# A change to a kernel

A Trainium2 kernel in raw Bass. Each change is traced through the code before it is run; then its result is given, and at the end why.

## The inputs

From the reference program:

~~~python
D_MODEL = 1024
BATCH = 1
SEQ = 256
DEPTH = 2
CHUNK = 64
D_PLE = 256
N_EVEN = (DEPTH + 1) // 2
N_ODD = DEPTH // 2
D_FF = 2816
A_HEADS = 8
A_KV_HEADS = 2
A_GROUP = A_HEADS // A_KV_HEADS
A_HEAD_DIM = 64
A_WIDTH = A_HEADS * A_HEAD_DIM
A_KV_WIDTH = A_KV_HEADS * A_HEAD_DIM
A_WINDOW = 128
A_PREV_CHUNKS = A_WINDOW // CHUNK
B_WIDTH = 512
B_BLOCKS = 8
B_BLOCK = B_WIDTH // B_BLOCKS
B_CONV = 4
RG_C = 8.0
AB_PROJ = A_WIDTH + 2 * A_KV_WIDTH + 2 * B_WIDTH
C_HEADS = 8
C_HEAD_DIM = 128
C_WIDTH = C_HEADS * C_HEAD_DIM
C_CONV = 4
C_PROJ = 4 * C_WIDTH + 2 * C_HEADS
DN_ALPHA = (2.0 * DEPTH) ** 0.25
DN_BETA = (8.0 * DEPTH) ** -0.25
LN_EPS = 1e-5
NORM_EPS = 1e-6
NEG = -1e30
GRID_W = 64
CTX_LEN = 256
HEAD_DIM = 64
A_GROUP_2 = A_HEADS // A_KV_HEADS
B_HEADS = 8
NA_ROWS = 8
NA_COLS = 16
Q_BLOCK = 128
ROPE_THETA = 10000.0
MLA_HEADS = 16
MLA_Q_LORA = 768
MLA_KV_LORA = 256
MLA_NOPE_DIM = 64
MLA_ROPE_DIM = 32
MLA_V_DIM = 64
CONV_WIDTH = 3
N_MOD = 6
EPS = 1e-6
def setup_inputs(seed=0):
    out = dict(first_inputs(seed))
    for name, value in second_inputs(seed + 1).items():
        if name != "x":
            out[name + "_2"] = value
    return out
def setup_inputs(seed=0):
    import zlib
    import numpy as np
    out = dict(_drawn_inputs(seed))
    spreads = {}
    factors = {'ple_bg': 8.0,
     'a_sinks': 8.0,
     'b_conv_b': 5.25,
     'b_ba': 8.0,
     'b_bx': 8.0,
     'c_norm_g': 8.0,
     'ctx_2': 5.83,
     'l0_q_gain_2': 8.0,
     'l0_k_gain_2': 8.0,
     'l0_rpb_2': 27.446,
     'l0_ln1_b_2': 2.795,
     'l0_conv_b_2': 8.0,
     'l0_ln2_b_2': 2.795,
     'l1_cq_gain_2': 8.0,
     'l1_ckv_gain_2': 8.0,
     'l1_w_uq_2': 5.629,
     'l1_ln1_b_2': 2.929,
     'l1_conv_b_2': 36.611,
     'l1_ln2_b_2': 2.867}
    for name, (base, spread) in spreads.items():
        noise = np.random.default_rng([zlib.crc32(name.encode()), seed]).standard_normal(out[name].shape)
        drawn = base * np.exp(spread * noise) if base else spread * noise
        out[name] = jnp.asarray(drawn.astype(out[name].dtype))
    for name, factor in factors.items():
        out[name] = (out[name] * factor).astype(out[name].dtype)
    return out
~~~

## The kernel

This version passes the check below. Parts that the changes do not touch are left out, as marked.

~~~python
from contextlib import ExitStack
import numpy as np
import concourse.bass as bass
from concourse import mybir
F32 = mybir.dt.float32
F32R = mybir.dt.float32r
ACT = mybir.ActivationFunctionType
ALU = mybir.AluOpType
AX = mybir.AxisListType
P = 128
D = 1024
KC = D // P
T = 256
F = 2816
NT = F // P
NPAIR = NT // 2
# ... lines 17 to 24 left out
STREAM = [
    ("ffn1_0", 3 * NPAIR), ("ab_in", 7), ("alibi", 2), ("ab_out", 4), ("ffn2_0", 3 * NPAIR),
    ("ple_p_0", 1), ("ple_g_0", 4),
    ("ffn1_1", 3 * NPAIR), ("c_g", 1), ("c_k", 4), ("c_v", 4), ("c_q", 4), ("c_z", 4), ("c_out", 4), ("ffn2_1", 3 * NPAIR),
    ("ple_p_1", 1), ("ple_g_1", 4),
    ("ada_0", 24), ("ada_1", 24), ("l0_in", 9), ("rpb", 2), ("l0_out", 4),
    ("l0_ffn", 2 * NPAIR + 12), ("l1_in", 5), ("l1_uq", 6), ("l1_ukv", 2), ("l1_out", 4), ("l1_ffn", 3 * NPAIR),
]
ROW = {}
_n = 0
for _name, _count in STREAM:
    ROW[_name] = _n
# ... lines 37 to 53 left out
CONSTS = [("ident", 128), ("mean", 128), ("ones", 128), ("mean64", 128), ("rot", 128),
          ("cosA", T), ("sinA", T), ("cosM", T), ("sinM", T),
          ("after", 128), ("upto", 128), ("upto64", 64), ("minus16", 64), ("in32", 64), ("in64", 64), ("ident64", 64),
          ("sum4", 32)]
CCOL = {}
_n = 0
for _name, _count in CONSTS:
    CCOL[_name] = _n
# ... lines 62 to 74 stand in the diff
       "l1_in": {0: 2, 1: 2, 2: 2, 3: 2, 4: 1}, "l1_uq": dict.fromkeys(range(6), 2), "l1_ukv": {0: 8, 1: 8},
       "l1_out": dict.fromkeys(range(4), 2)}
SPLIT = {"ab_in": [0, 1, 2, 3, 4, 5], "ab_out": [0, 1, 2, 3], "ple_g_0": [0, 1, 2, 3], "ple_g_1": [0, 1, 2, 3],
         **{name: [0, 1, 2, 3] for name in ("c_k", "c_v", "c_q", "c_z", "c_out")}}
LOADS = []
FREED = []
FIRST = {}
AT = {}
ADA_AT = []
ADA_BANK = ([0, 1, 2, 3, 5] + [6, 7, 3] + [6, 7, 6, 7, 6] + [6, 7, 3] + [6, 7, 6, 7, 6] + [6, 7, 3] + [3] * 16
            + [6, 7, 3] + [6, 7, 6, 7, 6])
TILES = []
TAKEN = []
TILE0 = {}
# ... lines 89 to 104 stand in the diff
            t0, load = len(TILES), n0
            for k in range(NPAIR):
                slots = [load, load + 1]
                LOADS.extend(ROW[name] + 2 * k + j for j in range(2))
                FREED.extend(("wl", t0 + 5 * k + 3 + j) for j in range(2))
                load += 2
                if k % 2 == 0:
                    LOADS.append(ROW[name] + 2 * NPAIR + k // 2)
                    FREED.append(("wl", t0 + 5 * min(k + 1, NPAIR - 1) + 5))
                    down = load
                    load += 1
                for half in range(2):
                    for j in range(2):
                        TILES.append((slots[j], False, half))
                        TAKEN.append(("gu", NT * ffn + 2 * k + half + 1))
                proj += 1
                TILES.append((down, True, k % 2))
                TAKEN.append(("pj", proj))
            for j in range(2):
                for k in range(NPAIR):
                    if k % 2 == 0:
                        LOADS.append(ROW[name] + 2 * NPAIR + 6 + k // 2)
                        FREED.append(("wl", t0 + (5 + j) * NPAIR + min(k + 1, NPAIR - 1) + 1))
                        down = load
                        load += 1
                    proj += 1
                    TILES.append((down, True, k % 2))
                    TAKEN.append(("pj", proj))
            assert load == len(LOADS) == n0 + count
# ... lines 134 to 147 stand in the diff
        if j0 == 0:
            FIRST[name] = n0
            TILE0[name], RAW0[name] = len(TILES), raw
        for j in range(j0, j0 + count):
            AT[name, j] = n0 + j - j0
            LOADS.append(ROW[name] + j)
            if j in SPLIT.get(name, ()):
                for half in range(2):
                    proj += 1
                    TILES.append((AT[name, j], name == "ab_out", half))
                    TAKEN.append(("pj", proj))
                FREED.append(("wl", len(TILES)))
            elif name in ("alibi", "rpb"):
                FREED.append(("scored", 2 * (j + 1) if name == "alibi" else 12 + 4 * (j + 1)))
            else:
# ... lines 163 to 170 stand in the diff
LNS = ["ffn1_0", "ab", "ffn2_0", "ffn1_1", "c", "ffn2_1", "l0_1x", "l0_1c", "l0_2x", "l0_2c", "l1_1", "l1_2"]
Z0 = {"ffn1_0": 0, "ab": 8, "ffn2_0": 16, "ffn1_1": 24, "c": 32, "ffn2_1": 40, "l0_1x": 48, "l0_1c": 56, "l0_2": 64,
      "l1_1": 80, "l1_2": 88}
# ... lines 174 to 179 left out
LN_COLS = ["l0_1", "l0_2", "l1_1"]
X_MADE = ["ffn1_0", "ffn2_0", "ffn1_1", "ffn2_1", "l1_2"]
LN_AB = {"ffn2_0": ("ab", 2), "ffn2_1": ("c", 10)}
X_AFTER = {"ffn1_0": "ab", "ab": "ffn2_0", "ffn2_0": "ple0", "ffn1_1": "c", "c": "ffn2_1", "ffn2_1": "ple1",
           "l0_1x": "l0_x", "l0_1c": "l0_c", "l1_1": "l1"}
FFN_LN = {"ffn1_0": "ffn1_0", "ffn2_0": "ffn2_0", "ffn1_1": "ffn1_1", "ffn2_1": "ffn2_1", "l1": "l1_2"}
ZIN = {k: i + 1 for i, k in enumerate(["ffn1_0", "ab", "ffn2_0", "ffn1_1", "c", "ffn2_1", "even", "l0_x", "l0_c",
                                       "odd", "l1"])}
XSPLITS = ["ffn1_0", "ab", "ab2", "ffn2_0", "ple0", "ffn1_1", "c", "c2", "ffn2_1", "ple1", "l0_x", "l0_c", "l1"]
ATT = [("ab", 8), ("e", 32), ("f", 16), ("m", 32)]
ATT0 = {"ab": 0, "e": 4, "f": 20, "m": 28}
# ... lines 191 to 201 left out
def build_program(nc, wstream, params, consts, xin, cin, pin, wab, out):
    with ExitStack() as top:
# ... lines 204 to 221 left out
        XH = put("XH", [8192])
        X, H = put("X", [2, KC, T], over=("XH", 0)), put("H", [2, KC, T], over=("XH", 16384))
        xc = put("xc", [2, KC, 2, T], F32R, ("XH", 0))
        xc_whole = put("xc_whole", [2, KC, 2, T], over=("XH", 0))
        Z = put("Z", [2, KC, T])
        big = put("big", [17408])
        wh = put("wh", [NB, KC, P], F32R, ("big", 0))
        wl = put("wl", [NB, KC, P], F32R, ("big", 24576))
# ... lines 230 to 288 left out
        signal = {"wl": low_part, "pj": proj_done, "gu": gate_up_done, "dn": down_done, "ada": ada_done,
                  "raw": raw_done, "scored": scored}
# ... lines 291 to 302 left out
        def tile_of(i):
            n, down, half = TILES[i]
            if down:
                return slot(n).rearrange("p (j c m) -> p j c m", j=2, m=P)[:, half, :, :]
# ... lines 307 to 310 left out
        def act_high(i):
            act.wait_ge(*loaded(TILES[i][0]))
            if PREV[i] is not None:
                name, value = TAKEN[PREV[i]]
                act.wait_ge(signal[name], value)
            act.activation(parts_of(i)[0], tile_of(i), ACT.Copy).then_inc(high_part, 1)
        def dve_low(i):
            hi, lo = parts_of(i)
            dve.wait_ge(high_part, i + 1)
            dve.tensor_tensor(lo, tile_of(i), hi.bitcast(F32), ALU.subtract).then_inc(low_part, 1)
        def act_xhigh(src):
            for c in range(0, KC, 2):
                act.activation(xs[:, c:c + 2, 0, :], src[:, c:c + 2, :], ACT.Copy).then_inc(x_high, 1)
# ... lines 324 to 359 left out
        ada = {"mm": 0, "copied": 0}
        def pe_ada(n):
            for _ in range(n):
# ... lines 363 to 367 left out
                if c == 0:
                    pe.wait_ge(*loaded(ADA_AT[a]))
# ... lines 370 to 415 left out
        def ln_half(name):
            return LN_HALF.get(name, 0)
        def ln_banks(name):
            return LN_BANKS.get(name, (4, 5))
# ... lines 420 to 464 left out
        def dve_pair(name, q, count=None):
            j = ln_half(name)
            dve.wait_ge(z_done, Z0[name] + 2 * q + 2 if count is None else count)
# ... lines 468 to 509 left out
        def dve_x(name):
            dve.wait_ge(z_gained, 8 * LNS.index(name) + 8)
            for c in range(KC):
                dve.tensor_scalar(X[:, 0, c, :], Z[:, 0, c, :], pcol(LN_GB[name][1], c), None, ALU.add).then_inc(x_done, 1)
# ... lines 514 to 525 left out
        def dve_layer_norm(name, ahead=()):
            for t in ahead[0:1]:
# ... lines 528 to 532 left out
            for t in ahead[1:2]:
# ... lines 534 to 539 left out
            if name in X_AFTER:
                dve_modulated_low(name, 1)
            dve_scaled(name, 3)
# ... lines 543 to 564 stand in the diff
            dve_gained(name, 1)
            dve_gained(name, 2)
            dve_low_of_gained(name, 1)
# ... lines 568 to 575 stand in the diff
            dve_scaled(name, 1)
            dve_scaled(name, 2)
            dve_modulated_low(name, 1)
            dve_scaled(name, 3)
            dve_modulated_low(name, 2)
            dve_modulated_low(name, 3)
# ... lines 582 to 597 left out
        def act_x_high(name, c):
# ... lines 599 to 601 left out
            else:
                g, b = ln_cols(name, c)
                act.wait_ge(z_normed, 4 * LN_LATE.index(name) + c // 2 + 1)
# ... lines 605 to 617 stand in the diff
            act_ada(ada_mms)
        def act_moments(name):
            for q in range(4):
# ... lines 621 to 625 left out
        def act_scale(name, halves=slice(0, 1)):
            if name in X_AFTER.values():
                act.wait_ge(x_high, x_parts(name) + 4)
            act.activation(Z[:, halves, :, :], X[:, halves, :, :], ACT.Copy, scale=ALPHA).then_inc(z_scaled, 1)
# ... lines 630 to 660 left out
        def pe_ffn(f, name):
            i0 = TILE0[name]
            def three(out, wi, x_hi, x_lo, c, start):
                w = BUF[wi]
                pe.matmul(out, wh[:, w, c, :], x_hi, start=start, stop=False, skip_group_check=True)
                pe.matmul(out, wl[:, w, c, :], x_hi, start=False, stop=False, skip_group_check=True)
# ... lines 667 to 694 left out
            pe.wait_ge(ada_copied, ada["mm"] // KC)
            down(0)
            for t in range(2, NT):
# ... lines 698 to 704 stand in the diff
            if src is not None:
                act_xhigh(src)
            def hidden(t):
                n, k, gate = NT * f + t, t % 4, ps[:, 4 + t % 4, 0:T]
                act.wait_ge(gate_up_done, n + 1)
                if conv is None:
                    act.activation(sg[:, k, :], gate, ACT.Silu).then_inc(silu_done, 1)
                else:
                    v = NT * (f - 4) + t
                    act.activation(cg[:, k, :], gate, ACT.Identity, scale=pcol(f"l{conv}_cw", NT + t),
                                   bias=pcol(f"l{conv}_cb", t)).then_inc(conv_mid, 1)
                    act.wait_ge(conv_side, 2 * v + 2)
                    act.activation(sg[:, k, :], cg[:, k, :], ACT.Silu).then_inc(silu_done, 1)
                act.wait_ge(hidden_done, n + 1)
                act.activation(hh[:, t % 2, :], hT[:, k, :], ACT.Copy).then_inc(hidden_high, 1)
            act_ada(copies)
            for i in range(ahead, 5):
                act_high(i0 + i)
            hidden(0)
            if name == "l1":
                act_residual("l1_1")
            else:
                if src is None:
                    act_residual_of_gained(name)
                else:
                    act_scale(name)
            act_high(i0 + 5)
            for t in range(1, NT):
# ... lines 733 to 742 stand in the diff
            def hidden(t):
                n, k = NT * f + t, t % 4
                gate, up = ps[:, 4 + k, 0:T], ps[:, 4 + k, T:2 * T]
                if conv is not None:
                    v = NT * (f - 4) + t
                    dve.wait_ge(conv_mid, v + 1)
                    dve.scalar_tensor_tensor(cg[:, k, 1:T], gate[:, 0:T - 1], pcol(f"l{conv}_cw", t), cg[:, k, 1:T],
                                             ALU.mult, ALU.add).then_inc(conv_side, 1)
                    dve.wait_ge(conv_side, 2 * v + 1)
                    dve.scalar_tensor_tensor(cg[:, k, 0:T - 1], gate[:, 1:T], pcol(f"l{conv}_cw", 2 * NT + t),
                                             cg[:, k, 0:T - 1], ALU.mult, ALU.add).then_inc(conv_side, 1)
                dve.wait_ge(silu_done, n + 1)
                dve.tensor_tensor(hT[:, k, :], sg[:, k, :], up, ALU.mult).then_inc(hidden_done, 1)
                dve.wait_ge(hidden_high, n + 1)
                dve.tensor_tensor(hl[:, t % 2, :], hT[:, k, :], hh[:, t % 2, :].bitcast(F32),
                                  ALU.subtract).then_inc(hidden_low, 1)
            for i in range(ahead, 5):
                dve_low(i0 + i)
            hidden(0)
            dve_low(i0 + 5)
            for t in range(1, NT):
# ... lines 764 to 769 stand in the diff
            dve.wait_ge(z_scaled, ZIN[name])
            for c in range(KC):
                if c % 2 == 0:
                    dve.wait_ge(*((down_bank, 3 * min(f, 4) + c // 2 + 1) if c < 6 else
                                  (down_done, NT * (min(f, 4) + 1))))
                y, z = ps[:, c // 2, (c % 2) * T:(c % 2 + 1) * T], Z[:, 0, c, :]
                dve.scalar_tensor_tensor(z, y, coef(c), z, ALU.mult, ALU.add).then_inc(z_done, 1)
                if c % 2 and name in FFN_LN:
                    dve_pair(FFN_LN[name], c // 2)
        def pe_raw_tiles(section, first, n_tiles, kc, rhs, N, bank, per_slot=2, M=P):
            for t in range(n_tiles):
                n = AT[section, first + t // per_slot]
# ... lines 782 to 796 left out
        def dve_softplus(use, src, sign, dst, tmp, tmp2):
            vdone(dve.tensor_scalar(dst, src, sign, None, ALU.mult))
# ... lines 799 to 845 left out
        def dve_attention(A, beside=()):
            n, G, base = A["n"], A["G"], ATT0[A["name"]]
            K = 1024 // G
            for i in range(n + 3):
                if i < n:
# ... lines 851 to 853 left out
                    top_ = dve.tensor_reduce(nm, ps[:, b0:b0 + 2, :].rearrange("p b (h k) -> p (b h) k", k=K), AX.X,
# ... lines 855 to 910 left out
        ab_y = put("ab_y", [8, T], over=("X", 8192))
# ... lines 912 to 920 left out
        lru_v = Steps(sem("lru_vector"), ["nsink", "c4", "conv", "cubic", "gelu", "la", "neg", "ix", "u", "y"])
        lru_a = Steps(sem("lru_scalar"), ["square", "tanh"] + [("gate", k) for k in range(8)] + ["a", "tanh_la", "root"])
        lru_p = sem("lru_gate_matmul")
        def ab_scores(i, banks):
            qt, hp = i // 2, i % 2
            n = FIRST["alibi"] + qt
# ... lines 927 to 941 left out
        att_ab = dict(name="ab", n=4, G=4, scores=ab_scores, pb=ab_pb, pt=ab_pt,
# ... lines 943 to 945 left out
        def pe_mixer_ab():
            t0 = TILE0["ab_in"]
            def bank(u):
                if 4 <= u < 12:
                    pe.wait_ge(ab_out_v, u - 3)
                elif u >= 12:
                    pe.wait_ge(ab_out_a, u - 11)
                return u % 4
            pe_two_tiles(t0, 0, 1, x_parts("ab"))
            pe_tile(t0 + 2, 2)
            pe.wait_ge(ada_copied, ada["mm"] // KC)
            pe_ada(8)
            for t in range(3, 12):
# ... lines 959 to 961 left out
                if t == 10:
                    pe.wait_ge(in_wab, 16)
                    pe.wait_ge(ada_copied, ada["mm"] // KC)
                    pe.wait_ge(*lru_v.at("conv"))
# ... lines 966 to 968 left out
            pe.wait_ge(*x_normed("ffn1_0"))
            pe_raw_tiles("ab_in", 6, 1, KC, lambda c: X[:, 0, c, :], T, lambda t: bank(12))
            w = slot(AT["ab_in", 6]).rearrange("p (c m) -> p c m", c=KC)
            pe_tokens(w[:, :, P:2 * P], KC, lambda c, tt: X[:, 0, c, tt * P:(tt + 1) * P], 2, P, lambda tt: bank(13 + tt))
# ... lines 973 to 976 left out
            for c in range(KC):
                i = TILE0["ab_out"] + c
                pe.wait_ge(x_low, 4 * XSPLITS.index("ab2") + c // 2 + 1)
                pe.wait_ge(low_part, i + 1)
                for o in range(KC):
                    y, w = ps[:, o // 2, (o % 2) * T:(o % 2 + 1) * T], BUF[i]
                    pe.matmul(y, wh[:, w, o, :], xs[:, c, 0, :], start=(c == 0 and o % 2 == 0), stop=False,
                              skip_group_check=True)
                    pe.matmul(y, wl[:, w, o, :], xs[:, c, 0, :], start=False, stop=False, skip_group_check=True)
# ... lines 986 to 988 left out
        def act_mixer_ab():
            t0 = TILE0["ab_in"]
            act_high(t0 + 2)
            act.wait_ge(*x_normed("ffn1_0"))
            act.dma_start(ab_w[:, :, :], wab).then_inc(in_wab, 16)
            act_scale("ab")
# ... lines 995 to 1016 left out
            act.wait_ge(*raw_tile("ab_in", 0))
            act.activation(ab_k[:, :], row(0), ACT.Copy).then_inc(ab_out_a, 1)
            for tt in range(2):
                act.wait_ge(*raw_tile("ab_in", 1 + tt))
# ... lines 1021 to 1029 left out
            t1 = TILE0["ab_out"]
            act.wait_ge(o_copied, 4)
            for q in range(4):
# ... lines 1033 to 1037 left out
                act.activation(xs[:, c, 0, :], ab_y[:, c, :], ACT.Copy).then_inc(x_high, 1)
                if q < 2:
                    act_high(t1 + 2 * q)
# ... lines 1041 to 1046 stand in the diff
                dve.tensor_scalar(ab_nsink, pcol("sink", 0, 8), -1.0, None, ALU.mult).then_inc(*lru_v("nsink"))
                dve.tensor_scalar(ab_hba, pcol("b_ba", 0, 4), 0.5, None, ALU.mult)
                dve.tensor_scalar(ab_hbx, pcol("b_bx", 0, 4), 0.5, None, ALU.mult)
                dve_softplus(0, pcol("b_lam", 0, 4), -1.0, ab_sp, ab_e1, ab_e2)
                dve.tensor_scalar(ab_c4, ab_sp, -4.0, None, ALU.mult).then_inc(*lru_v("c4"))
            def convolve(t):
                xt = ab_xb[:, t, :]
                vdone(dve.tensor_scalar(xt, ab_bx[:, t, 0:T], pcol("b_cw", t), pcol("b_cb", t), ALU.mult, ALU.add))
                for tap in range(1, 4):
# ... lines 1056 to 1059 left out
                    elif t == 3:
                        s.then_inc(*lru_v("conv"))
# ... lines 1062 to 1065 left out
            for t in range(12):
                if t + 2 < 12:
                    dve_low(t0 + t + 2)
                if t == 0:
                    dve_x("ffn1_0")
# ... lines 1071 to 1110 left out
            t1, k = TILE0["ab_out"], 4 * XSPLITS.index("ab2")
            for q in range(4):
# ... lines 1113 to 1118 left out
                    dve_low(t1 + 2 * q + 1)
                if q == 2:
                    dve_low(t1 + 4)
# ... lines 1122 to 1127 stand in the diff
                zc = Z[:, 0, c, :]
                dve.tensor_tensor(zc, zc, ps[:, c // 2, (c % 2) * T:(c % 2 + 1) * T], ALU.add).then_inc(z_done, 1)
                if c % 2:
                    dve_pair("ab", c // 2)
        def dve_add_branch(section, name, t, coef, half=0):
            if t == 0:
                dve.wait_ge(z_scaled, ZIN[{"l0_1x": "even", "l0_1c": "even", "l1_1": "odd"}.get(name, name)])
            if section in SPLIT:
                dve.wait_ge(*tile_done(TILE0[section] + t))
            else:
                dve.wait_ge(*raw_tile(section, 8 * half + t))
            z = Z[:, half, t, :]
            dve.scalar_tensor_tensor(z, row(t % 4), coef, z, ALU.mult, ALU.add).then_inc(z_done, 1)
        ple_pp, ple_th = (put(n, [8, T], over=(b, 8192)) for n, b in (("ple_pp", "X"), ("ple_th", "Z")))
# ... lines 1142 to 1158 left out
        def pe_ple(i):
            t0 = TILE0[f"ple_g_{i}"]
# ... lines 1161 to 1169 left out
        def act_ple(i, after):
            t0 = TILE0[f"ple_g_{i}"]
# ... lines 1172 to 1184 left out
        def dve_ple(i):
            t0 = TILE0[f"ple_g_{i}"]
# ... lines 1187 to 1191 left out
            for t in range(8):
# ... lines 1193 to 1198 left out
                dve.scalar_tensor_tensor(X[:, 0, t, :], ple_th[:, t, :], 0.5, X[:, 0, t, :], ALU.mult,
                                         ALU.add).then_inc(x_ple, 1)
        c_q, c_k, c_v = (put(n, [8, T], over=(b, 8192)) for n, b in (("c_q", "X"), ("c_k", "Z"), ("c_v", "H")))
        KB, Kd = put("c_KB", [8, 2, P], over=("H", 0)), put("c_Kd", [8, 2, P], over=("X", 0))
        c_eg, eD = put("c_eg", [8, T], over=("free", 0)), put("c_eD", [2, 8, CH], over=("free", 8192))
        c_small = put("c_small", [216], over=("free", 12288))
        P0, PT0, c_z = (put(n, s, over=("big", o)) for n, s, o in
                        (("c_P0", [2, 8, CH], 16384), ("c_PT0", [2, 8, CH], 20480), ("c_z", [8, T], 16384)))
# ... lines 1207 to 1212 left out
        V, nWT, c_ksq, c_o = put("c_V", [8, 2, P], over=("H", 8192)), KB, H[:, 0], c_k
# ... lines 1214 to 1228 left out
        c_tile = lambda t: (c_k, c_v, c_q)[t // 8][:, t % 8, :]
# ... lines 1230 to 1236 left out
        both = lambda *names: [(n, g) for n in names for g in G2]
        c_inv_p = Steps(sem("c_inverse_tensor"), both("kk", "L", "P1", "PT1", "Y1", "P2", "PT2", "Y2", "P3", "Y3", "T", "M1",
                                                      "X1", "T2", "M2", "X2"))
        c_inv_v = Steps(sem("c_inverse_vector"), both("LT", "PT0", "P0", "Y0", "Y1", "Y2", "L32", "Y3", "Ya", "Yb"))
        c_inv_a = Steps(sem("c_inverse_scalar"), both("L", "P1", "PT1", "P2", "PT2", "P3", "T", "M1", "T2", "M2"))
# ... lines 1242 to 1257 left out
        def pe_mixer_c():
            t0 = TILE0["c_k"]
# ... lines 1260 to 1278 left out
            def flipped(name, src, waits, bank):
# ... lines 1280 to 1348 left out
            pe.wait_ge(*x_normed("ffn1_1"))
            pe.wait_ge(*loaded(FIRST["c_g"]))
# ... lines 1351 to 1356 left out
            pe.wait_ge(ada_copied, ada["mm"] // KC)
# ... lines 1358 to 1361 left out
            pe.matmul(ps[:, 5, 16:32], const("after"), g_g, start=True, stop=True).then_inc(*c_gate_p("cum"))
# ... lines 1363 to 1392 left out
            for g in G2:
                chunk_products(4 + 2 * g, g, c_k).then_inc(*c_inv_p(("kk", g)))
# ... lines 1395 to 1458 left out
            chunk_products(2, 0, c_q).then_inc(c_att_p, 1)
# ... lines 1460 to 1466 left out
            chunk_products(2, 1, c_q).then_inc(c_att_p, 1)
# ... lines 1468 to 1477 left out
            pe.wait_ge(ada_copied, ada["mm"] // KC)
# ... lines 1479 to 1487 left out
            for t in range(8):
                if t >= 4:
                    pe.wait_ge(z_done, Z0["c"] + t - 3)
                if t == 3:
                    pe.wait_ge(ada_copied, ada["mm"] // KC)
                pe_tile(TILE0["c_out"] + t, t % 4, k if t == 0 else None)
        def act_mixer_c():
# ... lines 1495 to 1501 left out
            def square_k(k):
                act.wait_ge(c_silu, 2 * k + 2)
                act.activation(flat(c_ksq, k), flat(c_k, k), ACT.Square).then_inc(c_squared, 1)
# ... lines 1505 to 1530 left out
            act.wait_ge(*x_normed("ffn1_1"))
# ... lines 1532 to 1648 left out
            def z_tile(t):
                act.wait_ge(*tile_done(t0 + 24 + t))
                act.activation(c_z[:, t, :], row(t % 2), ACT.Silu if t < 6 else ACT.Copy).then_inc(c_z_a, 1)
# ... lines 1652 to 1671 left out
            for k in range(4):
                act.activation(flat(c_q, k), flat(c_q, k), ACT.Square, scale=(P * 1e-6) ** 0.5).then_inc(c_qsq, 1)
# ... lines 1674 to 1692 left out
            for k in range(4):
                if k == 1:
                    act.activation(c_z[:, 6:8, :], c_z[:, 6:8, :], ACT.Silu).then_inc(*c_o_a("z67"))
                act.wait_ge(*c_o_v.at(f"z{k}"))
# ... lines 1697 to 1702 stand in the diff
                x, y = row(t % 2), c_tile(t)
                dve.wait_ge(c_tap, t + 1)
                for back in range(1, 4):
# ... lines 1706 to 1756 left out
            def decayed_q(k):
                dve.wait_ge(c_silu, 24)
                dve.tensor_tensor(flat(c_eg, k), flat(c_eg, k), flat(c_q, k), ALU.mult).then_inc(c_qg, 1)
# ... lines 1760 to 1762 left out
            def gated_o(k):
                pair = flat(c_o, k)
                dve.scalar_tensor_tensor(pair, pair, pcol("c_ng"), flat(c_z, k), ALU.mult,
# ... lines 1766 to 1772 left out
            dve_x("ffn1_1")
# ... lines 1774 to 1777 left out
            dve.wait_ge(*raw_tile("c_g", 0))
# ... lines 1779 to 1930 left out
            for t in range(8):
                dve_add_branch("c_out", "c", t, 1.0)
                if t % 2:
# ... lines 1934 to 1939 stand in the diff
        e_xh, e_xl = put("e_xh", [2, KC, T], F32R, ("big", 32768)), put("e_xl", [2, KC, T], F32R, ("H", 0))
        e_yh, e_yl = put("e_yh", [2, 8, T], F32R, ("big", 0)), put("e_yl", [2, 8, T], F32R, ("big", 32768))
# ... lines 1942 to 1959 left out
        def act_slot_high(s):
# ... lines 1961 to 1965 left out
            elif s >= 2:
                before, k = E_SLOTS[s - 2]
                act.wait_ge(raw_done, FREED[FIRST[before] + k][1])
# ... lines 1969 to 1977 left out
        def pe_slot_tile(s, half, b, hi, lo, ready=None, before=0, N=2 * T):
            w_hi, w_lo = slot_parts(s)
            m = slice(half * P, (half + 1) * P)
# ... lines 1981 to 2229 left out
        def pe_both_ffn():
# ... lines 2231 to 2254 left out
            def last_down(j, k):
                i = B0 + NPAIR * j + k
                pe.wait_ge(low_part, i + 1)
                pe.wait_ge(f_low, NPAIR * j + k + 1)
# ... lines 2259 to 2380 left out
        def dve_both_ffn():
# ... lines 2382 to 2456 left out
            for m in range(1, 2 * NPAIR):
# ... lines 2458 to 2466 left out
                if k == 0:
# ... lines 2468 to 2471 left out
                    dve.wait_ge(*tile_done(B0 + NPAIR - 1))
# ... lines 2473 to 2489 left out
            dve.wait_ge(*tile_done(B0 + 2 * NPAIR - 1))
# ... lines 2491 to 2519 left out
        def pe_odd_mixer():
            pe.wait_ge(h_made, KC)
            half, both = lambda c: H[:, 0, c, :], lambda c: H[:, :, c, :]
# ... lines 2523 to 2534 left out
            pe_raw_tiles("l1_in", 0, 6, KC, half, T, bank_cq)
# ... lines 2536 to 2538 left out
            pe_raw_tiles("l1_in", 3, 2, KC, both, 2 * T, lambda t: 2 + t)
            pe_raw_tiles("l1_in", 4, 1, KC, both, 2 * T, lambda t: 0, per_slot=1, M=ROPE)
# ... lines 2541 to 2584 left out
            def bank_out(t):
                if t >= 4:
                    pe.wait_ge(z_done, Z0["l1_1"] + t - 3)
# ... lines 2588 to 2629 left out
        def dve_odd_mixer():
# ... lines 2631 to 2666 left out
            s.then_inc(*m_v_("q_rope"))
            for t in range(8):
                dve.wait_ge(*raw_tile("l1_ukv", t))
# ... lines 2670 to 2675 stand in the diff
        def tiles(section):
            return TILE0[section], TILE0[section] + 1
        def pe_program():
# ... lines 2679 to 2683 left out
            for i in range(2):
# ... lines 2685 to 2687 left out
                pe_layer_norm(("ab", "c")[i], fill)
# ... lines 2689 to 2695 left out
            pe_layer_norm("l1_1")
            pe_ffn(5, "l1")
            pe_layer_norm("l1_2")
        def act_program():
            for s, dst, src in ((in_params, PV[:, :], params), (in_x, X[:, 0, :, :], xin), (in_consts, CN[:, :], consts),
                                (in_p, PT_[:, :, :, :], pin)):
                act.dma_start(dst, src).then_inc(s, 16)
            act.wait_ge(in_params, 16)
            act.activation(cond[:, :, :, :], pcol("cond", 0, 16).rearrange("p (c j) -> p c j", j=2).unsqueeze(2)
# ... lines 2705 to 2725 stand in the diff
            act.dma_start(X[:, 1, :, :], cin).then_inc(in_ctx, 16)
            act_even_mixer()
# ... lines 2728 to 2734 stand in the diff
            act_factor("l1_2")
            for c in range(0, KC, 2):
                act.wait_ge(z_normed, 4 * LN_LATE.index("l1_2") + c // 2 + 1)
                act.activation(X[:, 0, c, :], Z[:, 0, c, :], ACT.Identity, scale=pcol("l1_ln2g", c),
                               bias=pcol("l1_ln2b", c)).then_inc(x_done, 1)
        def dve_program():
# ... lines 2741 to 2744 left out
                dve.tensor_scalar(ln_eps[:, at:at + KC], pcol(LN_GB[name][1], 0, KC), ALPHA, None, ALU.mult
                                  ).then_inc(eps_set, 1)
# ... lines 2747 to 2771 stand in the diff
            for q in range(4):
                dve_scaled("l1_2", q)
            for c in range(1, KC, 2):
                dve.wait_ge(z_normed, 4 * LN_LATE.index("l1_2") + c // 2 + 1)
                dve.tensor_scalar(X[:, 0, c, :], Z[:, 0, c, :], pcol("l1_ln2g", c), pcol("l1_ln2b", c), ALU.mult,
# ... lines 2777 to 2779 left out
        def sp_program():
            for n, r in enumerate(LOADS):
                if n >= RING:
                    name, value = FREED[n - RING]
                    sp.wait_ge(signal[name], value)
                src = wstream[bass.ds(r, 1), :, :].rearrange("a p n -> p (a n)")
                sp.dma_start(slot(n), src).then_inc(slot_loaded[n % RING], 16)
            sp.wait_ge(*x_normed("l1_2"))
            sp.dma_start(out, X[:, 0, :, :]).then_inc(out_done, 16)
# ... lines 2789 to 2801 left out
def _ffn_slots(dst, wg, wu, wd):
    for p in range(NPAIR):
# ... lines 2804 to 2807 left out
def _both_ffn_slots(dst, wg, wu, wd):
    for p in range(NPAIR):
# ... lines 2810 to 2812 left out
    for g in range(2):
        for t in range(NT):
            dst[2 * NPAIR + 6 * g + t // 4][:, (t % 4) * 512:(t % 4 + 1) * 512] = (
# ... lines 2816 to 2832 left out
def _rope_tables(dim, copies):
# ... lines 2834 to 2838 left out
    ang = np.tile(np.repeat(ang, 2, axis=1).T, (copies, 1))
    return np.cos(ang), np.sin(ang)
def _consts():
# ... lines 2842 to 2858 left out
    put("after", same(CH) & (a > b))
# ... lines 2860 to 2868 left out
def _layout(x):
    w = np.zeros((N_ROWS, P, SLOT), np.float32)
    def rows(name):
        return w[ROW[name]:ROW[name] + dict(STREAM)[name]]
# ... lines 2873 to 2880 left out
    _slots(rows("ab_in"), x["ab_w_in"][0][:, np.concatenate([768 + np.arange(1024), _pair_heads(256)])], 2 * P)
    rows("alibi")[:] = _alibi()
    ab_out = x["ab_w_out"][0][_pair_heads(512)]
    for j in range(4):
        rows("ab_out")[j] = _features(ab_out[j * 2 * P:(j + 1) * 2 * P]).reshape(P, -1)
    c_in = x["c_w_in"][0]
    _slots(rows("c_g"), c_in[:, 4 * D:], 16)
    for name, at in (("c_q", 0), ("c_k", D), ("c_v", 2 * D), ("c_z", 3 * D)):
        _slots(rows(name), c_in[:, at:at + D], 2 * P)
    _slots(rows("c_out"), x["c_w_out"][0], 2 * P)
# ... lines 2891 to 2927 left out
    both = np.stack([x["c_2"][0], x["c_ctx_2"]], axis=-1)
# ... lines 2929 to 2951 left out
~~~

## The check

Each version is built for the chip and then run in the instruction-level simulator with its race detector on. The run must end, and the outputs must be finite and agree with the reference within bounds. A version can fail by a data race, a semaphore race, a deadlock, NaN or inf, wrong values, a read of memory that it has not written, or a refusal by the build. The simulator fills memory that was never written with NaN and refuses most reads of bytes that still belong to an earlier tile. The race detector takes semaphore waits and drains, with what follows from them, as order. Queue order serves between TensorE's matmuls and transposes, except in the row-tile case below; on another engine it does not order a compute instruction's write after an earlier compute instruction's read, whatever the distance. It also counts as data races, when nothing orders them, two engines on one PSUM bank and 32-partition quadrant, reads included; two matmuls from different row tiles of one tiling mode into one bank and quadrant; and two Pool instructions in which different Q7 cores both read or both write the same 16 partitions, the cores being counted from each operand's start partition. A wait on an engine's compute instruction covers its earlier compute instructions. Most reads of SBUF or PSUM bytes last written under another tensor's name are refused, padding included.

## Change 1, to the kernel above

~~~diff
--- before.py
+++ after.py
@@ -62,13 +62,14 @@
     _n += _count
 N_CCOL = _n
 RING = 5
-SECTIONS = ([("ada", 5), ("ffn1_0", 33), ("ada", 3)] + [("ab_in", 1), ("ada", 1)] * 5
-            + [("ab_in", 2), ("alibi", 2), ("ab_out", 4), ("ada", 3), ("ffn2_0", 33), ("ple_p_0", 1)]
-            + [("ple_g_0", 1), ("ada", 1)] * 4 + [("ada", 1), ("ffn1_1", 33), ("ada", 3), ("c_g", 1)]
-            + [x for name in ("c_k", "c_v", "c_q", "c_z") for x in [(name, 1), ("ada", 1)] * 4]
-            + [("c_out", 4), ("ada", 3), ("ffn2_1", 33), ("ple_p_1", 1)] + [("ple_g_1", 1), ("ada", 1)] * 4
+SECTIONS = ([("ada", 5), ("ffn1_0", 33), ("ada", 1), ("ab_in", 1), ("ada", 3)] + [("ab_in", 1), ("ada", 1)] * 4
+            + [("ab_in", 2), ("alibi", 2), ("ab_out", 4), ("ada", 1), ("ffn2_0", 33), ("ple_p_0", 1)]
+            + [("ple_g_0", 1), ("ada", 1)] * 4 + [("ada", 1), ("ffn1_1", 33), ("ada", 1), ("c_k", 1), ("ada", 2), ("c_g", 1), ("ada", 1)]
+            + [x for name, n in (("c_k", 3), ("c_v", 4), ("c_q", 4), ("c_z", 4)) for x in [(name, 1), ("ada", 1)] * n]
+            + [("c_out", 4), ("ada", 1), ("ffn2_1", 33), ("ple_p_1", 1)] + [("ple_g_1", 1), ("ada", 1)] * 4
             + [("ada", 1), ("l0_in", 9), ("rpb", 2), ("l0_out", 4), ("l0_ffn", 40),
                ("l1_in", 5), ("l1_uq", 6), ("l1_ukv", 2), ("l1_out", 4), ("l1_ffn", 33)])
+ADA_IN = {"ffn2_0": 2, "ffn2_1": 2}
 FFNS = ["ffn1_0", "ffn2_0", "ffn1_1", "ffn2_1", "l0", "l1"]
 RAW = {"ab_in": {6: 3}, "ple_p_0": {0: 8}, "c_g": {0: 1}, "ple_p_1": {0: 8},
        "l0_in": {0: 2, 1: 2, 2: 2, 3: 2, 4: 2, 5: 2, 6: 2, 7: 4, 8: 0}, "l0_out": {0: 10, 1: 2, 2: 2, 3: 2},
@@ -89,16 +90,17 @@
 RAW0 = {}
 BUF = []
 PREV = []
+def _ada_slots(count):
+    for j in range(count):
+        LOADS.append(ROW["ada_0"] + len(ADA_AT))
+        ADA_AT.append(len(LOADS) - 1)
+        FREED.append(("ada", len(ADA_AT)))
 def _plan():
-    ada = raw = ffn = proj = 0
+    raw = ffn = proj = 0
     for name, count in SECTIONS:
         n0 = len(LOADS)
         if name == "ada":
-            for j in range(count):
-                ADA_AT.append(len(LOADS))
-                LOADS.append(ROW["ada_0"] + ada)
-                ada += 1
-                FREED.append(("ada", ada))
+            _ada_slots(count)
             continue
         if name == "l0_ffn":
             FIRST["l0"], TILE0["l0"] = n0, len(TILES)
@@ -134,14 +136,18 @@
             ffn += 1
             continue
         if count == 3 * NPAIR:
-            LOADS.extend(ROW[name] + j for j in range(count))
-            key = FFNS[ffn]
+            key, at = FFNS[ffn], []
             FIRST[key], TILE0[key] = n0, len(TILES)
+            for j in range(count):
+                if j == 2:
+                    _ada_slots(ADA_IN.get(key, 0))
+                at.append(len(LOADS))
+                LOADS.append(ROW[name] + j)
+                FREED.append(("wl", TILE0[key] + 3 * (2 * (j // 3) + 1) + j % 3 + 1))
             for t in range(NT):
                 for k in range(3):
-                    TILES.append((n0 + 3 * (t // 2) + k, k == 2, t % 2))
+                    TILES.append((at[3 * (t // 2) + k], k == 2, t % 2))
                     TAKEN.append(("dn", NT * min(ffn, 4) + t + 1) if k == 2 else ("gu", NT * ffn + t + 1))
-            FREED.extend(("wl", TILE0[key] + 3 * (2 * (j // 3) + 1) + j % 3 + 1) for j in range(count))
             ffn += 1
             continue
         j0 = sum(1 for section, _ in AT if section == name)
@@ -163,8 +169,15 @@
                 raw += RAW[name][j]
                 FREED.append(("raw", raw))
     first, last, both = TILE0["c_k"], TILE0["c_out"] + 8, TILE0["l0"]
+    turn = {"ffn1_1": 0, "ffn2_1": 4, "ple_g_1": 4}
     for i in range(len(TILES)):
-        BUF.append((i - first) % 4 if first <= i < last else (i - both) % 4 if both <= i < both + 7 * NPAIR else i % NB)
+        name = max((k for k in reversed(TILE0) if TILE0[k] <= i), key=TILE0.get)
+        if first <= i < last:
+            BUF.append((i - first) % 4)
+        elif both <= i < both + 7 * NPAIR:
+            BUF.append((i - both) % 4)
+        else:
+            BUF.append((i - TILE0[name] + turn[name]) % NB if name in turn else i % NB)
         PREV.append(max((j for j in range(i) if BUF[j] == BUF[i]), default=None))
 NB = 6
 _plan()
@@ -543,22 +556,18 @@
             if name in X_AFTER:
                 dve_modulated_low(name, 2)
                 dve_modulated_low(name, 3)
-        def dve_moments(name, ahead=()):
+        def dve_moments(name):
             i = MOMENTS.index(name)
-            for t in ahead[0:1]:
-                dve_low(t)
             dve_square_pair(name, 2)
             dve_square_pair(name, 3)
-            for t in ahead[1:2]:
-                dve_low(t)
             dve.wait_ge(square_of_mean, i + 1)
             dve_less_mean(name, 0)
             dve.wait_ge(var_done, LNS.index(name) + 1)
             dve.tensor_tensor(lnv[:, 0:T], row(5), rstd[:, 0:T], ALU.subtract).then_inc(var_ready, 1)
             dve_less_mean(name, 1)
             dve_less_mean(name, 2)
-        def dve_norm_to_parts(name, ahead=()):
-            dve_moments(name, ahead)
+        def dve_norm_to_parts(name):
+            dve_moments(name)
             dve_gained(name, 0)
             dve_less_mean(name, 3)
             dve_low_of_gained(name, 0)
@@ -568,8 +577,8 @@
             dve_gained(name, 3)
             dve_low_of_gained(name, 2)
             dve_low_of_gained(name, 3)
-        def dve_norm_to_modulated(name, ahead=()):
-            dve_moments(name, ahead)
+        def dve_norm_to_modulated(name):
+            dve_moments(name)
             dve_scaled(name, 0)
             dve_less_mean(name, 3)
             dve_modulated_low(name, 0)
@@ -605,13 +614,9 @@
                 h = act.activation(x_target(name, 0, c), Z[:, ln_half(name), c, :], ACT.Identity, scale=g, bias=b)
             if c % 2:
                 h.then_inc(x_high, 1)
-        def act_layer_norm(name, ada_mms=0, ahead=()):
+        def act_layer_norm(name, ada_mms=0):
             act.preload_act_table_set("natural_log_exp_and_others")
-            for t in ahead[0:1]:
-                act_high(t)
             act_moments(name)
-            for t in ahead[1:2]:
-                act_high(t)
             act_factor(name)
             for c in range(KC):
                 act_x_high(name, c)
@@ -698,7 +703,7 @@
                 gate_up(t)
                 down(t - 1)
             down(NT - 1)
-        def act_ffn(f, name, src, conv=None, ahead=0, copies=0):
+        def act_ffn(f, name, src, conv=None, ahead=0, copies=0, after=()):
             i0 = TILE0[name]
             if f:
                 act.wait_ge(gate_up_done, NT * f)
@@ -733,10 +738,13 @@
                 if t + 1 < NT:
                     act_high(i0 + 3 * t + 3)
                     act_high(i0 + 3 * t + 4)
+                else:
+                    for i in after:
+                        act_high(i)
                 hidden(t)
                 if t + 1 < NT:
                     act_high(i0 + 3 * t + 5)
-        def dve_ffn(f, name, src, coef, conv=None, ahead=0):
+        def dve_ffn(f, name, src, coef, conv=None, ahead=0, after=()):
             i0 = TILE0[name]
             if src is not None:
                 dve_xlow(name, src)
@@ -764,6 +772,9 @@
                 if t + 1 < NT:
                     dve_low(i0 + 3 * t + 3)
                     dve_low(i0 + 3 * t + 4)
+                else:
+                    for i in after:
+                        dve_low(i)
                 hidden(t)
                 if t + 1 < NT:
                     dve_low(i0 + 3 * t + 5)
@@ -1041,6 +1052,8 @@
                     act_high(t1 + 2 * q + 1)
             for t in (6, 7):
                 act_high(t1 + t)
+            for i in tiles("ffn2_0"):
+                act_high(i)
         def dve_mixer_ab():
             t0 = TILE0["ab_in"]
             def gate_columns():
@@ -1122,6 +1135,8 @@
                     dve_low(t1 + 5)
             for t in (6, 7):
                 dve_low(t1 + t)
+            for i in tiles("ffn2_0"):
+                dve_low(i)
             dve.wait_ge(*tile_done(t1 + 7))
             dve.wait_ge(z_scaled, ZIN["ab"])
             for c in range(KC):
@@ -1697,6 +1712,8 @@
                 act.activation(xs[:, 2 * k:2 * k + 2, 0, :], c_o[:, 2 * k:2 * k + 2, :], ACT.Copy).then_inc(x_high, 1)
             for t in range(4, 8):
                 act_high(TILE0["c_out"] + t)
+            for i in tiles("ffn2_1"):
+                act_high(i)
         def dve_mixer_c():
             t0 = TILE0["c_k"]
             def convolve(t):
@@ -1934,6 +1951,8 @@
                     dve_pair("c", t // 2)
                 if t + 4 < 8:
                     dve_low(TILE0["c_out"] + t + 4)
+                elif t + 2 < 8:
+                    dve_low(tiles("ffn2_1")[t - 4])
         e_qA, e_qB, e_kB, e_vB = (put("e_" + n, s, over=("big", 8192 * i)) for i, (n, s) in enumerate(
             (("qA", [4, 2 * T]), ("qB", [4, 2 * T]), ("kB", [4, 2 * T]), ("vB", [4, 512]))))
         e_y = put("e_y", [2, 8, T], over=("big", 32768))
@@ -2670,6 +2689,8 @@
                 dve.tensor_copy(m_k[0:NOPE, 2 * t + 1, :], ps[64:128, t % 4, :]).then_inc(*m_v_(f"kn{t}"))
             dve_attention(att_m)
             for t in range(8):
+                if 2 <= t < 4:
+                    dve_low(tiles("l1")[t - 2])
                 dve_add_branch("l1_out", "l1_1", t, MOD[:, 1, 16 + t, 0:1])
                 if t % 2:
                     dve_pair("l1_1", t // 2)
@@ -2705,21 +2726,21 @@
                            .broadcast_to([P, KC, 16, 2]), ACT.Silu).then_inc(cond_ready, 1)
             act_ada(40)
             act.wait_ge(in_x, 16)
-            act_ffn(0, "ffn1_0", X[:, 0])
+            act_ffn(0, "ffn1_0", X[:, 0], after=tiles("ab_in"))
             act.wait_ge(eps_set, 3)
-            act_layer_norm("ffn1_0", 64, ahead=tiles("ab_in"))
+            act_layer_norm("ffn1_0", 64)
             act_mixer_ab()
-            act_layer_norm("ab", 128, ahead=tiles("ffn2_0"))
-            act_ffn(1, "ffn2_0", None, ahead=2)
-            act_layer_norm("ffn2_0", ahead=tiles("ple_g_0"))
+            act_layer_norm("ab", 128)
+            act_ffn(1, "ffn2_0", None, ahead=2, after=tiles("ple_g_0"))
+            act_layer_norm("ffn2_0")
             act_ple(0, "ffn2_0")
             act.wait_ge(x_ple, 8)
-            act_ffn(2, "ffn1_1", X[:, 0], copies=168)
-            act_layer_norm("ffn1_1", 192, ahead=tiles("c_k"))
+            act_ffn(2, "ffn1_1", X[:, 0], copies=168, after=tiles("c_k"))
+            act_layer_norm("ffn1_1", 192)
             act_mixer_c()
-            act_layer_norm("c", 344, ahead=tiles("ffn2_1"))
-            act_ffn(3, "ffn2_1", None, ahead=2)
-            act_layer_norm("ffn2_1", ahead=tiles("ple_g_1"))
+            act_layer_norm("c", 344)
+            act_ffn(3, "ffn2_1", None, ahead=2, after=tiles("ple_g_1"))
+            act_layer_norm("ffn2_1")
             act_ple(1, "ffn2_1")
             act_ada(384)
             act.wait_ge(ple_sum, 16)
@@ -2728,7 +2749,9 @@
             act_both_ffn()
             act_odd_mixer()
             act.wait_ge(valued, ATT0["m"] + 16)
-            act_layer_norm("l1_1", ahead=tiles("l1"))
+            for i in tiles("l1"):
+                act_high(i)
+            act_layer_norm("l1_1")
             act_ffn(5, "l1", None, conv=1, ahead=2)
             act.preload_act_table_set("natural_log_exp_and_others")
             act_moments("l1_2")
@@ -2747,25 +2770,25 @@
             for s in (in_x, in_consts):
                 dve.wait_ge(s, 16)
             half = lambda c: 0.5
-            dve_ffn(0, "ffn1_0", X[:, 0], half)
-            dve_norm_to_parts("ffn1_0", tiles("ab_in"))
+            dve_ffn(0, "ffn1_0", X[:, 0], half, after=tiles("ab_in"))
+            dve_norm_to_parts("ffn1_0")
             dve_mixer_ab()
-            dve_norm_to_parts("ab", tiles("ffn2_0"))
-            dve_ffn(1, "ffn2_0", None, half, ahead=2)
-            dve_norm_to_parts("ffn2_0", tiles("ple_g_0"))
+            dve_norm_to_parts("ab")
+            dve_ffn(1, "ffn2_0", None, half, ahead=2, after=tiles("ple_g_0"))
+            dve_norm_to_parts("ffn2_0")
             dve_ple(0)
-            dve_ffn(2, "ffn1_1", X[:, 0], half)
-            dve_norm_to_parts("ffn1_1", tiles("c_k"))
+            dve_ffn(2, "ffn1_1", X[:, 0], half, after=tiles("c_k"))
+            dve_norm_to_parts("ffn1_1")
             dve_mixer_c()
-            dve_norm_to_parts("c", tiles("ffn2_1"))
-            dve_ffn(3, "ffn2_1", None, half, ahead=2)
-            dve_norm_to_parts("ffn2_1", tiles("ple_g_1"))
+            dve_norm_to_parts("c")
+            dve_ffn(3, "ffn2_1", None, half, ahead=2, after=tiles("ple_g_1"))
+            dve_norm_to_parts("ffn2_1")
             dve_ple(1)
             dve_adaln()
             dve_even_mixer()
             dve_both_ffn()
             dve_odd_mixer()
-            dve_norm_to_modulated("l1_1", tiles("l1"))
+            dve_norm_to_modulated("l1_1")
             dve_ffn(5, "l1", None, lambda c: MOD[:, 1, 40 + c, 0:1], conv=1, ahead=2)
             dve_moments("l1_2")
             dve_less_mean("l1_2", 3)
~~~

### Trace

1. Hunks in order.
 - `SECTIONS`, `ADA_IN`: one `ab_in` slot and one `c_k` slot move ahead of some ada slots; two ada slots move inside `ffn2_0` and two inside `ffn2_1`.
 - `_ada_slots`, `_plan`: builds `LOADS`, `ADA_AT`, `FREED`, `TILES` for that order.
 - `turn`: changes `BUF`/`PREV` for `ffn1_1`, `ffn2_1`, `ple_g_1`.
 - Layer-norm helpers lose `ahead`; the FFN helpers gain `after` at t = 21.
 - Mixers ab and c, and the l1 part, split the next FFN's first two tiles earlier, touching `wh`, `wl`, `high_part`, `low_part`.
 - The two programs: matching call arguments.

2. Ada count. Printed sections: 5+1+3+4+1+4+1+1+2+1+15+1+4+1 = 44, plus 4 from `ADA_IN`, gives 48. That equals the 24+24 rows and the length of `ADA_BANK` (5+3+5+3+5+3+16+3+5). Checkpoints: 8 slots for `act_layer_norm("ffn1_0", 64)`, 13 before `ab` (128 is 16), 21 for copies=168, 24 for 192, 40 by `c_out`, 43 for 344. `ab_in` has 1+4+2 = 7 slots, `c_k` 1+3 = 4.

3. Is `FREED` still index-aligned with `LOADS`? `_ada_slots` appends to both, and the FFN loop appends both per j, with `at` holding true positions. For `ffn2_0`, `at` = 60, 61, then ada 62, 63, then 64. Tile entries use `at[3*(t//2)+k]`. Aligned.

4. First FFN, ring of 5. Ada 0-4, FFN 5-37, ada 38, `ab_in` 0 at 39, ada 40-42, `ab_in` 1 at 43. At t = 21 ACT runs `act_high(66)`, which needs load 39, hence FREED[34] = wl 60; DVE has passed that before t = 21. Load 38 needs wl 59. BUF[66] = 0, PREV is tile 60 with ("gu", 21); tile 67 follows 61, also gu 21. `hidden(20)` already waits for that gate. The last down tile 65 was split in the t = 20 trip, so its weights do not hold up PE's `down(21)`, which still needs `hidden(21)`. Order stays 65, 66, 67 on both ACT and DVE, so `high_part >= i+1` keeps its meaning.

5. Does the moved ada order starve the norm? Ada 6, 7, 8 are loads 38, 40, 41; loads 40, 41, 42 need wl 64, 65, 66, all reached in the FFN. Load 43 needs ada 6, load 44 needs wl 68, which tiles 66 and 67 supply. Load 47 needs ada 9 at 42, exactly where it stood before. From 43 to 59, positions equal the old ones. No cycle appears.

6. Mixer ab. `ab_out` 55-58, ada 59, `ffn2_0` 60, 61, ada 62, 63. Loads 60 and 61 need the first four `ab_out` tiles low; 62 and 63 need the other four. DVE issues all eight lows before `dve_low(86)`. Tiles 86, 87 take buffers 2, 3, last used by 80, 81; ACT waits for their pj counts, produced by `ab_out` c = 2, 3, whose x parts and lows precede. Load 64 waits for ada 14 at 59, consumed in the norm. It closes without a cycle.

7. `ffn2_0` ends at load 94; `ple_p_0` 95, `ple_g_0` 96. Load 96 needs FREED[91], j = 29, TILE0+60. Tiles 152, 153 have buffers 2, 3, previous 146, 147, both gate/up of t = 20. Same form as step 4.

8. `turn` and the name search. `ple_p_0` and `ple_g_0` share TILE0; `reversed` puts the later key first and `max` keeps it, so `ple_g_1` wins over `ple_p_1`. `ffn1_1` starts at 160 with buffer 0, previous 156; 163 gets 3, previous 159. `c_k` starts at 226, buffers 0, 1, previous 220, 221: gate/up of t = 20. Without the turn they would have hit other tiles, and `PREV` is computed from `BUF` anyway.

9. c_k region. With n the first ada after `ffn1_1`: ada 22, c_k0, ada 23, 24, c_g, ada 25, c_k1. Load n+6 needs c_k0 low (done in the FFN), n+8 needs ada 24, n+9 needs c_g raw. Before, c_k2 at n+8 already needed c_g raw, so c_g is consumed before c_k2; the new condition is looser. Load n+10 needs ada 25. Fine.

10. `ffn2_1` starts at 266 with buffers 4, 5: `wh` bytes 16384-24575, the bytes of `c_z`. Is `c_z` still being read? `gated_o` on DVE reads it; ACT does `act.wait_ge(*c_o_v.at(f"z{k}"))` for every k before copying `c_o`, then splits c_out 4-7, then writes. That wait orders the write after DVE's reads. `P0`/`PT0` were overlaid by `c_z` earlier. `wl` 4, 5 occupy 40960-49151; the DVE write follows the ACT high. Other tensors there are on left-out lines.

11. Order and loads in c. DVE: t = 0..3 lows c_out 4..7, t = 4, 5 lows the two new tiles; ACT has the same order. With c_out at m..m+3, ada m+4, the new tiles m+5, m+6 need c_out 0, 1 low; ada m+7, m+8 need c_out 2, 3 low. PE c_out t waits for z_done t-3, which DVE supplies ahead of those lows. Tile 268 has buffer 0, previous 262, a c_out tile. `ple_g_1` at 332 continues with 4, previous 326, gate/up; l0 at 340 picks buffers 0..3 with previous 334-337.

12. l1. Tiles 417, 418 have buffers 3, 4. Previously the second high followed the moments and both lows followed all of `l1_out`. Now ACT writes both after `valued` reaches 44, and DVE writes the lows at t = 2, 3. Does the l1_out operand lie in `wh[4]`, `wl[3]` or `wl[4]`? Its placement is left out; attention inputs are covered by `valued`. For hanging: load of tile 418 needs the first l1_out slot's raw count, that is tiles 0 and 1, which wait for no `z_done`. Progress is assured.

13. `tiles` is defined later in the enclosing function but called only when the programs run. Copy before `preload_act_table_set` is harmless: the Trainium skill's ScalarE page puts copy in every table set.

14. Ring positions, tile order and buffer waits all agree. The riskiest printed access is `wh[4:6]` over `c_z`, closed by the `c_o_v` waits; the residual risk is the hidden l1 layout. The forecast is a pass.

Verdict before the run: it passes the check (chance of passing: 80 in 100).

### Result

The version passed the check. It also gave the right result on a Trainium2 chip.

## Why change 1 passed

A near version deadlocked:

~~~text
DeadlockException: Deadlock detected!
simulate(): machine quiescent with 55 timeline(s) still parked — deadlock:
  core 0 I-10187: parked on SemWait { wait: SyncWait { sync_type: semaphore, id: 129, ant_name: Some("hidden_low_done"), wait_mode: sem_ge_imm, wait_value: Some(88), wait_reg: None }, receive_overhead_ns: 29 }
  core 0
~~~

From that version to this one:

~~~diff
--- before.py
+++ after.py
@@ -172,5 +172,5 @@
     turn = {"ffn1_1": 0, "ffn2_1": 4, "ple_g_1": 4}
     for i in range(len(TILES)):
-        name = max((k for k in TILE0 if TILE0[k] <= i), key=TILE0.get)
+        name = max((k for k in reversed(TILE0) if TILE0[k] <= i), key=TILE0.get)
         if first <= i < last:
             BUF.append((i - first) % 4)
~~~

The riskiest place is the early split of the next section's first two tiles. In the last trip of `act_ffn`, `for i in after: act_high(i)` stands before `hidden(t)`, so nothing it waits for may need hidden 21 of the same FFN.

`ple_p_1` and `ple_g_1` both have `TILE0` 332. `reversed(TILE0)` makes `max` return `ple_g_1`, which is in `turn`. Tiles 332 and 333 then take buffers 4 and 5, last used by 326 and 327. Both of those are gate/up tiles of t = 20 and wait for ("gu", 87), which is met before the last trip.

Without `reversed`, `max` returns `ple_p_1`, which is not in `turn`, and `i % NB` gives buffers 2 and 3. The previous users are 330, with ("gu", 88), and 331, the last down tile, with ("dn", 88). ACT waits for down 88 ahead of `hidden(21)`. PE's last down needs the low part of that hidden tile, number 66 + 22 = 88. This matches the message's wait on `hidden_low_done` for 88, which is likely PE's; the message names no engine. The deciding rule comes from the code: a wait placed before `hidden(21)` must not need that FFN's last down.

The trace in hindsight. The forecast was right. Step 8 decided it, with "`max` keeps it, so `ple_g_1` wins", completed by step 11's "previous 326, gate/up". Step 8's remark that `PREV` is "computed from `BUF` anyway" is true, but it protects only the data. It did not say that a `PREV` of 331 would close a wait cycle, which is what the near run shows.

Steps 10 and 12 left layouts open: the other tensors over `wl` 4 and 5, and the `l1_out` operand. The pass settles both for the checker. Steps 9 and 12 also leaned on left-out PE lines for when raw slots are consumed.

To carry over. When weight tiles are split ahead of the last step of the section before, compute each one's buffer and that buffer's previous user, and check that its release does not depend on the step still to be issued. Where sections share a start index, also check which name a tie in the lookup returns.
